# A change to a kernel

A Trainium2 kernel in Tile. Each change is traced through the code before it is run; then its result is given, and at the end why.

## The inputs

From the reference program:

~~~python
D_MODEL = 1024
BATCH = 1
SEQ = 512
DEPTH = 2
GRID_W = 64
CTX_LEN = 256
EPS = 1e-6
D_MIX = D_MODEL
A_WIDTH = D_MIX // 4
A_HEADS = 4
A_HEAD_DIM = A_WIDTH // A_HEADS
CHUNK = 128
B_WIDTH = D_MIX // 2
SSM_GROUP = 16
SSM_GROUPS = B_WIDTH // SSM_GROUP
SSM_STATE = 64
C_WIDTH = D_MIX - A_WIDTH - B_WIDTH
POOL_WINDOWS = (2, 4, 8, 16)
POOL_GROUP = C_WIDTH // len(POOL_WINDOWS)
D_IN = 2 * A_WIDTH + B_WIDTH + C_WIDTH
D_FF = ((-(-8 * D_MODEL // 3) + 255) // 256) * 256
kernel_name = "hybrid_gmlp_s5_pool_dit_prefix"
~~~

The reference program's inputs, by name, type and shape:

~~~text
x: float32 [1, 512, 1024]
c: float32 [1, 1024]
ctx: float32 [1, 256, 1024]
c_ctx: float32 [1024]
w_mod: float32 [2, 1024, 6144]
b_mod: float32 [2, 6144]
norm_mix_pre: float32 [2, 1024]
norm_mix_post: float32 [2, 1024]
norm_ffn_pre: float32 [2, 1024]
norm_ffn_post: float32 [2, 1024]
w_in: float32 [2, 1024, 1280]
w_out: float32 [2, 1024, 1024]
sgu_w: float32 [2, 4, 128, 128]
sgu_b: float32 [2, 4, 128]
ssm_lam_re: float32 [2, 2, 32, 64]
ssm_lam_im: float32 [2, 2, 32, 64]
ssm_log_dt: float32 [2, 2, 32]
ssm_b_re: float32 [2, 2, 32, 64, 16]
ssm_b_im: float32 [2, 2, 32, 64, 16]
ssm_c_re: float32 [2, 2, 32, 16, 64]
ssm_c_im: float32 [2, 2, 32, 16, 64]
ssm_d: float32 [2, 32, 16]
glu_w: float32 [2, 512, 512]
glu_b: float32 [2, 512]
pool_w: float32 [2, 4, 64, 64]
pool_scale: float32 [2, 256]
ffn_w_gate: float32 [2, 1024, 2816]
ffn_w_up: float32 [2, 1024, 2816]
ffn_w_down: float32 [2, 2816, 1024]
~~~

## The kernel

This version passes the check below. Parts that the changes do not touch are left out, as marked.

~~~python
import math
from contextlib import ExitStack
import numpy as np
import concourse.bass as bass
import concourse.tile as tile
from concourse import mybir
from concourse._compat import with_exitstack
F32 = mybir.dt.float32
F32R = mybir.dt.float32r
AF = mybir.ActivationFunctionType
ALU = mybir.AluOpType
D = 1024
SEQ = 512
CTX = 256
DEPTH = 2
D_IN = 1280
D_FF = 2816
NF = D_FF // 128
G = 32
EPS = 1e-6
POOL_WINDOWS = (2, 4, 8, 16)
NCH = 96
# ... lines 23 to 63 left out
def tile_backbone(ctx, tc, A, out, dbg=None):
    nc = tc.nc
    V, S, GP, PE = nc.vector, nc.scalar, nc.gpsimd, nc.tensor
    dma = nc.sync.dma_start
    PS = bass.MemoryType.PSUM
    cst = ctx.enter_context(tc.tile_pool(name="cst", bufs=1))
    big = ctx.enter_context(tc.tile_pool(name="big", bufs=5))
    wp = ctx.enter_context(tc.tile_pool(name="wp", bufs=2))
    q4p = ctx.enter_context(tc.tile_pool(name="q4p", bufs=8))
    sp = ctx.enter_context(tc.tile_pool(name="sp", bufs=1))
    pp = ctx.enter_context(tc.tile_pool(name="pp", bufs=4, space=PS))
    dr = ctx.enter_context(tc.tile_pool(name="dr", bufs=1, space=bass.MemoryType.DRAM))
    cnt = [0]
    def nm(s):
        cnt[0] += 1
        return f"{s}_{cnt[0]}"
    def q4(shape, dt=F32, s="q4"):
        return q4p.tile(shape, dt, tag="q4", name=nm(s))
# ... lines 82 to 90 stand in the diff
    def split(raw, hi, lo):
        S.copy(hi, raw)
        V.tensor_sub(lo, raw, hi)
    def wblock(src, shape):
        raw = wp.tile(shape, F32, tag="raw", name=nm("raw"), bufs=3)
        dma(raw, src)
        hi = wp.tile(shape, F32R, tag="whi", name=nm("whi"), bufs=2)
        lo = wp.tile(shape, F32R, tag="wlo", name=nm("wlo"), bufs=2)
        split(raw, hi, lo)
        return hi, lo
    def mm3(ps, lhi, llo, rhi, rlo, start, stop):
        PE.matmul(ps, lhi, rhi, start=start, stop=False, skip_group_check=True)
        PE.matmul(ps, lhi, rlo, start=False, stop=False, skip_group_check=True)
        PE.matmul(ps, llo, rhi, start=False, stop=stop, skip_group_check=True)
    def mm(ps, lhsT, rhs, start=True, stop=True, **k):
        PE.matmul(ps, lhsT, rhs, start=start, stop=stop, skip_group_check=True, **k)
    def bc(ap, shape):
        return ap.to_broadcast(shape)
    ident = cst.tile([128, 128], F32, name="ident")
    dma(ident, A["k_id"])
    rows = q4([16, 128], s="crows")
# ... lines 112 to 115 left out
    mask01 = cst.tile([128, 1, NCH], F32, name="mask01")
# ... lines 117 to 122 left out
    ps = aux()
    PE.transpose(ps[:, :16], rows, ident[:16, :16])
    S.activation(csil[:, :, 0], ps[:, 0:8], AF.Silu)
    S.activation(csil[:, :, 1], ps[:, 8:16], AF.Silu)
    vecT = cst.tile([128, 60], F32, name="vecT")
    cols = [cst.tile([128, 4, 2, 8], F32, name=f"cols{l}") for l in range(DEPTH)]
    def rsq(ss, n, scale):
        t = sp.tile([128, 4], F32, tag="rs1", name=nm("rs1"), bufs=4)
        r = sp.tile([128, 4], F32, tag="rs2", name=nm("rs2"), bufs=8)
# ... lines 132 to 139 stand in the diff
            mm(ps[32 * j:32 * j + 32, :256], bc(ident[0:1, 0:1], [1, 32]),
               bm[:, 256 * j:256 * j + 256], start=True, stop=False, tile_position=(0, 32 * j))
        for k in range(8):
            raw = wp.tile([128, 1024], F32, tag="raw", name=nm("wm"), bufs=3)
            dma(raw, A["w_mod"][l, k * 128:(k + 1) * 128, m * 1024:(m + 1) * 1024])
# ... lines 145 to 156 stand in the diff
        for r in range(2):
            o = cols[l][:, q, r, :].rearrange("p (j h) -> p h j", h=2)
            if npcol is None:
                V.tensor_copy(o, pv[:, :, :, r])
            else:
# ... lines 162 to 187 stand in the diff
        return ss[:, 0:1]
    def norm_tile(x, xn=None):
        if xn is None:
            xn = q4([128, 1024], s="xn")
        ss = sumsq(x, xn)
        r = rsq(ss, 1, 1.0 / D)
        V.tensor_scalar(xn, x, r[:, 0:1], None, op0=ALU.mult)
        return xn
    def to_hT(l, sub, pr, xns, hhi, hlo):
        lane = 1 if pr == 0 else 0
        for k2 in range(4):
            ps = aux()
            for kk in range(2):
                for i in range(2):
                    k = 2 * k2 + kk
                    PE.transpose(ps[:, 256 * kk + 128 * i:256 * kk + 128 * i + 128],
                                 xns[i][:, 128 * k:128 * k + 128], ident)
            for kk in range(2):
                k = 2 * k2 + kk
                h32 = sp.tile([128, 256], F32, tag="h32", name=nm("h32"), bufs=2)
                S.activation(h32, ps[:, 256 * kk:256 * kk + 256], AF.Identity,
                             scale=cols[l][:, 2 * sub, lane, k:k + 1],
                             bias=cols[l][:, 2 * sub + 1, lane, k:k + 1])
                o = (slice(None), k, slice(256 * pr, 256 * pr + 256))
                V.tensor_copy(hhi[o], h32)
                V.tensor_sub(hlo[o], h32, hhi[o])
    xd = {}
    ssm = {}
    def ssm_params():
        n = [0]
        def st(s=None):
            n[0] += 1
            return sp.tile([128, 64], F32, tag=f"pr{n[0]}", name=nm("pr"))
        ldt = sp.tile([128, 4], F32, tag="ldt", name="ldt")
        dma(ldt[:, 0:1], A["ssm_log_dt"].rearrange("l k (g o) -> (l k g) o", o=1))
        raw = q4([128, 8, 64], s="praw")
# ... lines 224 to 239 left out
        V.tensor_scalar(a, lre, dt, None, op0=ALU.mult)
        V.tensor_scalar(th, lim, dt, None, op0=ALU.mult)
        V.tensor_scalar(k, th, 1.0 / (2 * math.pi), MAGIC, op0=ALU.mult, op1=ALU.add)
        V.tensor_scalar(k, k, MAGIC, None, op0=ALU.subtract)
# ... lines 244 to 250 left out
        S.activation(sh, r, AF.Sin, scale=0.5)
# ... lines 252 to 255 left out
        V.tensor_scalar(E1, E1, 1.0, None, op0=ALU.subtract)
        h, u = W[:, 8], W[:, 9]
        V.tensor_scalar(h, a, 0.1, 1.0, op0=ALU.mult, op1=ALU.add)
# ... lines 259 to 263 left out
        V.tensor_scalar(u, u, 0.25, None, op0=ALU.is_lt)
# ... lines 265 to 267 left out
        V.tensor_scalar(ea, E1, 1.0, None, op0=ALU.add)
# ... lines 269 to 287 left out
        PT = cst.tile([128, 7, 2, G], F32, name="PT")
        for b0, b1 in ((0, 4), (4, 7)):
# ... lines 290 to 295 left out
            pv = ps[:, :128 * (b1 - b0)].rearrange("p (i l k g) -> p i l k g", l=2, k=2, g=G)
# ... lines 297 to 301 left out
        lam = {1: (PT[:, 0], PT[:, 1])}
        PW = cst.tile([128, 4, 2, G], F32, name="PW")
        UW = cst.tile([128, 7, 2, 2, G], F32, name="UW")
# ... lines 305 to 312 left out
        lam[2] = (PW[:, 0], PW[:, 1])
        lam[4] = (PW[:, 2], PW[:, 3])
        csq(lam[2], lam[1])
        csq(lam[4], lam[2])
# ... lines 317 to 319 left out
        up = [(UW[:, i, 0], UW[:, i, 1]) for i in range(7)]
        csq(up[0], (u4[:, 0], u4[:, 1]))
        for i in range(1, 7):
            csq(up[i], up[i - 1])
        r8 = PT[:, 6]
        for _ in range(3):
            V.tensor_mul(r8, r8, r8)
        ssm["lam"], ssm["q"], ssm["up"], ssm["r8"] = lam, (PT[:, 2], PT[:, 3]), up, r8
    def cmul(eng, o, a_, b_, t1, t2):
        eng.tensor_tensor(t1, a_[0], b_[0], op=ALU.mult)
        eng.tensor_tensor(t2, a_[1], b_[1], op=ALU.mult)
        eng.tensor_tensor(o[0], t1, t2, op=ALU.subtract)
        eng.tensor_tensor(t1, a_[0], b_[1], op=ALU.mult)
# ... lines 333 to 339 stand in the diff
        Bt, Ct = [], []
        for n_, s_ in enumerate(("re", "im")):
            b = bcl[:, n_].rearrange("p (g h) -> p g h", h=16)
            c = bcl[:, 2 + n_].rearrange("p (k q) -> p k q", k=2)
            for k in range(2):
                dma(b[64 * k:64 * k + 64], A[f"ssm_b_{s_}"][l, k, gs].rearrange("g p h -> p g h"))
                dma(c[:, k, :], A[f"ssm_c_{s_}"][l, k, gs].rearrange("g h p -> (g h) p"))
            Bt.append(b)
            Ct.append(c)
        def par(pair, n):
            return [bc(p[:, l, gs][:, :, None], [128, 8, n]) for p in pair]
        small = q4([128, 5, 8, 16], s="small")
# ... lines 352 to 424 stand in the diff
        K_ = dr.tile([8, 16, 240], F32, name=nm("Kd"))
# ... lines 426 to 447 stand in the diff
        dma(raw, A["sgu_w"][l].rearrange("h p q -> p h q"))
        ps = aux()
        for h in range(4):
            PE.transpose(ps[:, 128 * h:128 * h + 128], raw[:, h], ident)
        S.copy(wsT.rearrange("p h q -> p (h q)"), ps)
        pbd = cst.tile([128, 2, 128], F32, name=nm("pbd"), tag="pbd")
        V.memset(pbd, 0.0)
        for w in range(4):
# ... lines 456 to 463 stand in the diff
        bag = sp.tile([128, 4, 2], F32, tag="bag", name=nm("bag"), bufs=2)
        for h in range(4):
            V.bn_stats(bst[:, h], uv[:, 256 + 64 * h:256 + 64 * h + 64])
            V.bn_aggr(bag[:, h], bst[:, h])
        r = rsq(bag[:, :, 1], 4, 1.0)
        for h in range(4):
            V.tensor_scalar(vn[:, 64 * h:64 * h + 64], uv[:, 256 + 64 * h:256 + 64 * h + 64],
                            bag[:, h, 0:1], r[:, h:h + 1], op0=ALU.subtract, op1=ALU.mult)
        ps2 = aux()
        for h in range(4):
            mm(ps2[:, 64 * h:64 * h + 64], wsT[:, h], vn[:, 64 * h:64 * h + 64])
        for h in range(4):
            V.scalar_tensor_tensor(a_[:, 64 * h:64 * h + 64], ps2[:, 64 * h:64 * h + 64],
                                   vecT[:, 44 + 4 * l + h:45 + 4 * l + h], uv[:, 64 * h:64 * h + 64],
                                   op0=ALU.add, op1=ALU.mult)
        ps3 = aux()
        for j in range(2):
            PE.transpose(ps3[:, 128 * j:128 * j + 128], a_[:, 128 * j:128 * j + 128], ident)
        pv = ps3[:, :256].rearrange("p (j t) -> p j t", j=2)
        o = slice(128 * i, 128 * i + 128)
        S.copy(mac[:, 0, 0:2, o], pv)
        V.tensor_sub(mac[:, 1, 0:2, o], pv, mac[:, 0, 0:2, o])
    def pool_tail(l, m, n, o, pbd, mac):
        ps = aux()
        for pr in range(2):
            mm(ps[:, n * pr:n * pr + n], pbd[:, pr], m[:, n * pr:n * pr + n])
        for pr in range(2):
# ... lines 491 to 495 left out
    def mix_C_lat(l, pz, i, pbd, mac):
        q = q4([128, 1024], s="cmix")
        S.copy(q[:, 0:256], pz)
        ps = aux()
        for w in range(4):
            mm(ps[64 * (w % 2):64 * (w % 2) + 64, 128 * (w // 2):128 * (w // 2) + 128],
               q[:, 64 * w:64 * w + 64], poolL[:, w], tile_position=(0, 64 * (w % 2)))
        S.copy(q[:, 256:512], ps[:, :256])
        pool_tail(l, q[:, 256:512], 128, slice(128 * i, 128 * i + 128), pbd, mac)
    def mix_C_ctx(l, pzs, pbd, mac):
        q = q4([128, 1024], s="cmixc")
        pcs = []
        for kb in range(2):
            S.copy(q[:, 256 * kb:256 * kb + 256], pzs[kb])
            pc = q4([128, 4, 256], s="pc")
            dma(pc, A["k_pc"][kb])
            pcs.append(pc)
        ps = aux()
        for w in range(4):
            for kb in range(2):
                mm(ps[64 * (w % 2):64 * (w % 2) + 64, 256 * (w // 2):256 * (w // 2) + 256],
                   q[:, 256 * kb + 64 * w:256 * kb + 64 * w + 64], pcs[kb][:, w],
                   start=kb == 0, stop=kb == 1, tile_position=(0, 64 * (w % 2)))
# ... lines 519 to 537 stand in the diff
        U = sp.tile([128, 4, NCH], F32, tag="U", name=nm("U"), bufs=2)
        Ur = sp.tile([128, 4, NCH], F32, tag="Ur", name=nm("Ur"), bufs=1)
        S.copy(U, pv)
        S.copy(Ur[:, :, 0:32], pv[:, :, 31::-1])
        S.copy(Ur[:, :, 32:96], pv[:, :, 95:31:-1])
        Vp = []
        for i in range(2):
            ps = aux()
            vv = ps[:, :4 * NCH].rearrange("p (g c) -> p g c", g=4)
            for g in range(4):
                mm(vv[0:64, g], Et[:, 0, g, i], U[:, g], tile_position=(0, 0))
                mm(vv[64:128, g], Et[:, 1, g, i], Ur[:, g], tile_position=(0, 64))
            Vp.append(vv)
        return U, Vp, tab, Ft, Tw[0]
    def ssm_rot(l, bt, st, wk, lat_only):
        U, Vp, tab, Ft, T_ = st
        co, si = tab[:, 0], tab[:, 1]
# ... lines 555 to 564 left out
        V.tensor_tensor_scan(fl(Wr), fl(dec), fl(Wr), 0.0, op0=ALU.mult, op1=ALU.add)
        V.tensor_tensor_scan(fl(Wi), fl(dec), fl(Wi), 0.0, op0=ALU.mult, op1=ALU.add)
        Sr = sp.tile([128, 4, NCH], F32, tag="Sr", name=nm("Sr"), bufs=1)
        Si = sp.tile([128, 4, NCH], F32, tag="Si", name=nm("Si"), bufs=1)
# ... lines 569 to 582 left out
    def ssm_y(l, bt, st, SS, yq):
        U, Vp, tab, Ft, T_ = st
        Sr, Si = SS
        ps = aux()
        pv = ps.rearrange("p (g t h) -> p g t h", g=4, t=8)
        for g in range(4):
            o = ps[:96, 128 * g:128 * g + 128]
            mm(o, U[:, g], T_[:, 4 * (bt % 2) + g], start=True, stop=False)
            mm(o, Sr[:, g], Ft[:, 0, g], start=False, stop=False)
            mm(o, Si[:, g], Ft[:, 1, g], start=False, stop=True)
        S.activation(yq[:96, :, 4 * (bt % 2):4 * (bt % 2) + 4, :].rearrange("p t g h -> p g t h"),
# ... lines 594 to 600 stand in the diff
            oh = gT[:, 0, q, :].rearrange("p (c t) -> p t c", t=8)[:, 4 * hf:4 * hf + 4]
# ... lines 602 to 611 stand in the diff
        for k in range(0, 8, 2):
# ... lines 613 to 618 stand in the diff
        wk = [zslot[:, 4096 + 384 * i:4480 + 384 * i].rearrange("p (g c) -> p g c", g=4) for i in range(5)]
        for s in range(8):
            ps = acc()
# ... lines 622 to 631 stand in the diff
                hi, lo = wblock(w_in[:, k:k + 2, 0:512], [128, 2, 512])
                for kk in range(2):
                    for i in rnd:
                        o = slice(128 * i, 128 * i + 128)
# ... lines 636 to 642 stand in the diff
                if n % 2 == 0:
                    ps = acc()
                bk[i] = ps[:, 256 * (n % 2):256 * (n % 2) + 256]
            for k in range(0, 8, 4):
                hi, lo = wblock(w_in[:, k:k + 4, 1024:1280], [128, 4, 256])
                for kk in range(4):
                    for i in tiles:
                        o = slice(128 * i, 128 * i + 128)
                        mm3(bk[i], hhi[:, k + kk, o], hlo[:, k + kk, o], hi[:, kk], lo[:, kk],
                            k + kk == 0 and i % 2 == 0, k + kk == 7)
            if not lat_only:
# ... lines 654 to 673 stand in the diff
            filler(bt)
        mb = bigt([128, 2, 4, 768], F32R, "mb")
        tok0 = 256 if lat_only else 0
        nh = (768 - tok0) // 2
        glu = A["glu_w"][l].rearrange("(k p) c -> p k c", p=128)
        for mh in range(2):
            hi, lo = wblock(glu[:, :, 256 * mh:256 * mh + 256], [128, 4, 256])
            for mm_ in range(2):
                m = 2 * mh + mm_
                for h in range(2):
                    o = slice(tok0 + nh * h, tok0 + nh * h + nh)
                    ps = acc()
                    for k in range(4):
                        c_ = slice(128 * mm_, 128 * mm_ + 128)
                        mm3(ps[:, :nh], hi[:, k, c_], lo[:, k, c_], gT[:, 0, k, o], gT[:, 1, k, o],
                            k == 0, k == 3)
                    sg = q4([128, 2, 512], s="sg")
# ... lines 691 to 701 left out
    def residual(xt, halves, Gt, dst=None):
# ... lines 703 to 708 left out
        for h in range(2):
            c_ = slice(512 * h, 512 * h + 512)
            V.scalar_tensor_tensor(t[:, c_], halves[h], r[:, 0:1], Gt[:, c_], op0=ALU.mult, op1=ALU.mult)
        V.tensor_add(xt, xt, t)
        return t
    def out_proj(l, mac, mb, Gs):
        lat_only = l == DEPTH - 1
        tiles = list(range(2, 6)) if lat_only else list(range(6))
        w_out = A["w_out"][l].rearrange("(k p) c -> p k c", p=128)
        src = [(mac, 0), (mac, 1), (mb, 0), (mb, 1), (mb, 2), (mb, 3), (mac, 2), (mac, 3)]
        h2 = [bigt([128, 8, 768], F32R, "h2") for _ in range(2)]
        def run(rnd, h, pss):
            for k in range(0, 8, 2):
                hi, lo = wblock(w_out[:, k:k + 2, 512 * h:512 * h + 512], [128, 2, 512])
                for kk in range(2):
                    t_, c_ = src[k + kk]
                    for i in rnd:
# ... lines 726 to 732 stand in the diff
        for n, i in enumerate(tiles):
            m0[i] = mt[:, n]
            S.copy(m0[i], pss[i])
        half = len(tiles) // 2
        xns = {}
        for rnd in (tiles[:half], tiles[half:]):
            pss = {i: acc() for i in rnd}
            run(rnd, 1, pss)
            for i in rnd:
                xt = q4([128, 1024], s="xt")
                dma(xt, xd[i])
                t = residual(xt, (m0[i], pss[i]), Gs[1 if i < 2 else 0])
                xo = dr.tile([128, 1024], F32, name=nm("xd"))
                dma(xo, xt)
                xd[i] = xo
                xns[i] = norm_tile(xt, t)
# ... lines 749 to 760 stand in the diff
        wd = A["ffn_w_down"][l].rearrange("(f p) c -> p f c", p=128)
        act = [bigt([128, 8, 768], F32R, "act") for _ in range(2)]
        mt = bigt([128, 6, 1024], F32, "m")
# ... lines 764 to 769 stand in the diff
                pu = [acc() for _ in pieces]
                for whi, wlo, pb in ((ghi, glo, pg), (uhi, ulo, pu)):
                    for (o, n), ps in zip(pieces, pb):
                        for k in range(8):
                            mm3(ps[:, :n], whi[:, k], wlo[:, k], h2[0][:, k, o:o + n], h2[1][:, k, o:o + n],
                                k == 0, k == 7)
                for (o, n), p1, p2 in zip(pieces, pg, pu):
                    sg = q4([128, 512], s="fsg")
                    S.activation(sg[:, :n], p1[:, :n], AF.Silu)
                    V.tensor_mul(sg[:, :n], sg[:, :n], p2[:, :n])
                    S.copy(act[0][:, fl, o:o + n], sg[:, :n])
                    V.tensor_sub(act[1][:, fl, o:o + n], sg[:, :n], act[0][:, fl, o:o + n])
                filler(f)
            last = pi == 2
            def run(rnd, h, pss):
                for f in range(0, nf, 2):
                    hi, lo = wblock(wd[:, f0 + f:f0 + f + 2, 512 * h:512 * h + 512], [128, 2, 512])
                    for ff in range(2):
                        for i in rnd:
                            o = slice(128 * i, 128 * i + 128)
                            mm3(pss[i], act[0][:, f + ff, o], act[1][:, f + ff, o], hi[:, ff], lo[:, ff],
                                f + ff == 0, f + ff == nf - 1)
            def add(i, h, ps):
                d = mt[:, i, 512 * h:512 * h + 512]
                if pi == 0:
                    S.copy(d, ps)
                else:
                    V.tensor_add(d, d, ps)
# ... lines 798 to 806 stand in the diff
                    if last and h == 1:
                        xt = q4([128, 1024], s="xt")
                        dma(xt, xd[i])
                        t = residual(xt, (mt[:, i, 0:512], mt[:, i, 512:1024]), Gs[1 if i < 2 else 0])
                        if lat_only:
                            dma(out[0, 128 * (i - 2):128 * (i - 2) + 128, :], xt)
                            continue
                        xo = dr.tile([128, 1024], F32, name=nm("xd"))
                        dma(xo, xt)
                        xd[i] = xo
                        dump(f"x1_{i}", xt)
                        xnn[i] = norm_tile(xt, t)
                        if i == 1:
                            hnext.extend(bigt([128, 8, 768], F32R, "h") for _ in range(2))
                        if i % 2 == 1:
                            to_hT(l + 1, 0, i // 2, (xnn[i - 1], xnn[i]), *hnext)
    xnn = {}
    hnext = []
    xts = {}
    vrow = q4([60, 128], s="vrow")
    for n_, r0, w in (("norm_mix_pre", 0, 16), ("norm_ffn_pre", 16, 16), ("glu_b", 32, 8),
                      ("pool_scale", 40, 4), ("sgu_b", 44, 8), ("ssm_d", 52, 8)):
        a_ = A[n_]
        if n_ == "sgu_b":
            s_ = a_.rearrange("l h q -> (l h) q")
        elif n_ == "ssm_d":
            s_ = a_.rearrange("l (b g) h -> (l b) (g h)", b=4)
        else:
            s_ = a_.rearrange("l (k p) -> (l k) p", p=128)
        dma(vrow[r0:r0 + w], s_)
    ps = aux()
    PE.transpose(ps[:, :60], vrow, ident[:60, :60])
    V.tensor_copy(vecT, ps[:, :60])
# ... lines 840 to 901 stand in the diff
        "ffn_w_gate", "ffn_w_up", "ffn_w_down"]
_OUTS = [((1, 512, 1024), "float32")]
def kernel(**inputs):
    import concourse.bacc as _bacc
    from concourse.bass_utils import run_bass_kernel_spmd as _run
    nc = _bacc.Bacc("TRN2", target_bir_lowering=False, num_devices=1)
    arrays, args = {}, {}
    named = {n: np.ascontiguousarray(inputs[n]) for n in _INS}
    named.update(host_consts())
# ... lines 911 to 915 left out
    for i, (shape, dtype) in enumerate(_OUTS):
        dt = mybir.dt.from_np(np.dtype(dtype))
        outs.append(nc.dram_tensor(f"out_{i}_dram", shape, dt, kind="ExternalOutput").ap())
# ... lines 919 to 922 left out
~~~

## The check

Each version is built for the chip and then run in the instruction-level simulator with its race detector on. The run must end, and the outputs must be finite and agree with the reference within bounds. A version can fail by a data race, a semaphore race, a deadlock, NaN or inf, wrong values, a read of memory that it has not written, or a refusal by the build. The simulator fills memory that was never written with NaN and refuses most reads of bytes that still belong to an earlier tile. Tile gives a tile its slot at its first write; tiles of one tag take their slots in the order in which the code first writes them, while other ready work may be reordered; a deadlock over slots is found when the kernel is built. The race detector takes semaphore waits and drains, with what follows from them, as order. Queue order serves between TensorE's matmuls and transposes, except in the row-tile case below; on another engine it does not order a compute instruction's write after an earlier compute instruction's read, whatever the distance. It also counts as data races, when nothing orders them, two engines on one PSUM bank and 32-partition quadrant, reads included; two matmuls from different row tiles of one tiling mode into one bank and quadrant; and two Pool instructions in which different Q7 cores both read or both write the same 16 partitions, the cores being counted from each operand's start partition. A wait on an engine's compute instruction covers its earlier compute instructions. Most reads of SBUF or PSUM bytes last written under another tensor's name are refused, padding included.

## Change 1, to the kernel above

~~~diff
--- before.py
+++ after.py
@@ -82,9 +82,13 @@
     def bigt(shape, dt, s="big"):
         return big.tile(shape, dt, tag="big", name=nm(s))
     def acc():
-        return pp.tile([128, 512], F32, tag="acc", bufs=4, name=nm("acc"))
+        return pp.tile([128, 512], F32, tag="acc", bufs=3, name=nm("acc"))
     def aux():
-        return pp.tile([128, 512], F32, tag="aux", bufs=4, name=nm("aux"))
+        return pp.tile([128, 512], F32, tag="aux", bufs=3, name=nm("aux"))
+    def prt():
+        return pp.tile([128, 512], F32, tag="pr", bufs=1, name=nm("pr"))
+    def mdt():
+        return pp.tile([128, 512], F32, tag="md", bufs=1, name=nm("md"))
     def dump(key, ap):
         if dbg is not None and key in dbg:
             dma(dbg[key], ap)
@@ -132,8 +136,8 @@
         GP.tensor_scalar(t[:, :n], ss, scale, EPS, op0=ALU.mult, op1=ALU.add)
         GP.tensor_tensor(r[:, :n], t[:, :n], bc(mhalf, [128, n]), op=ALU.pow)
         return r
-    def mod_rows(l, m):
-        ps = aux()
+    def mod_rows(l, m, res):
+        ps = mdt()
         bm = wp.tile([1, 1024], F32, tag="raw", name=nm("bm"), bufs=3)
         dma(bm, A["b_mod"][l:l + 1, m * 1024:(m + 1) * 1024])
         for j in range(4):
@@ -145,12 +149,16 @@
             for j in range(4):
                 mm(ps[32 * j:32 * j + 32, :256], csil[:, k, :], raw[:, 256 * j:256 * j + 256],
                    start=False, stop=k == 7, tile_position=(0, 32 * j))
+            if k % 2 == 1:
+                yield
         M = sp.tile([128, 256], F32, tag="M", name=nm("M"), bufs=2)
         S.copy(M, ps[:, :256])
-        return M
+        res.append(M)
     def mod_cols(l, m, q, npcol):
-        M = mod_rows(l, m)
-        ps = aux()
+        res = []
+        yield from mod_rows(l, m, res)
+        M = res[0]
+        ps = mdt()
         for h in range(2):
             PE.transpose(ps[:, 128 * h:128 * h + 128], M[:, 128 * h:128 * h + 128], ident)
         pv = ps[:, :256].rearrange("p (h j r) -> p h j r", h=2, j=4)
@@ -162,26 +170,29 @@
                 V.scalar_tensor_tensor(o, pv[:, :, :, r], 1.0,
                                        vecT[:, npcol:npcol + 8].rearrange("p (j h) -> p h j", h=2),
                                        op0=ALU.add, op1=ALU.mult)
-    def mod_G(l, m, which, lanes):
-        M = mod_rows(l, m)
-        npost = q4([1, 1024], s="npost")
-        dma(npost, A["norm_mix_post" if which == 0 else "norm_ffn_post"][l:l + 1, :])
+        yield
+    gd = {}
+    def mod_G(l, m):
+        res = []
+        yield from mod_rows(l, m, res)
+        g_ = dr.tile([2, 4, 256], F32, name=nm("gd"))
+        for r in range(2):
+            dma(g_[r], res[0][r:128:32, :])
+        gd[l, m] = g_
+        yield
+    def load_G(l, m, lanes):
+        nb = q4([128, 1024], s="nb")
+        w = A["norm_mix_post" if m == 2 else "norm_ffn_post"]
+        dma(nb, w[l:l + 1, :].to_broadcast([128, 1024]))
         Gs = {}
         for r in lanes:
             Gs[r] = q4([128, 1024], s="G")
-        for h in range(2):
-            for r in lanes:
-                ps = aux()
-                for jj in range(2):
-                    j = 2 * h + jj
-                    mm(ps[:, 256 * jj:256 * jj + 256], bc(ident[:, 32 * j + r:32 * j + r + 1], [128, 128]), M)
-                S.copy(Gs[r][:, 512 * h:512 * h + 512], ps)
-            ps = aux()
-            mm(ps, bc(ident[0:1, 0:1], [1, 128]), npost[:, 512 * h:512 * h + 512])
-            for r in lanes:
-                g = Gs[r][:, 512 * h:512 * h + 512]
-                V.tensor_mul(g, g, ps)
+            dma(Gs[r], gd[l, m][r:r + 1].rearrange("r j c -> r (j c)").to_broadcast([128, 1024]))
+            V.tensor_mul(Gs[r], Gs[r], nb)
         return Gs
+    def drain(g):
+        for _ in g:
+            pass
     def sumsq(x, junk):
         ss = sp.tile([128, 4], F32, tag="ss", name=nm("ss"), bufs=8)
         S.activation(junk, x, AF.Square, accum_out=ss[:, 0:1])
@@ -333,7 +344,7 @@
         eng.tensor_tensor(t2, a_[1], b_[0], op=ALU.mult)
         eng.tensor_tensor(o[1], t1, t2, op=ALU.add)
     Ed, Fd, Kd, Td = {}, {}, {}, {}
-    def ssm_block(l, blk, engX, engY, engT):
+    def ssm_block(l, blk):
         g0 = 8 * blk
         gs = slice(g0, g0 + 8)
         bcl = q4([128, 4, 128], s="bcl")
@@ -352,73 +363,81 @@
         bbar = (small[:, 0], small[:, 1])
         nbim = small[:, 2]
         Cc = (small[:, 3], small[:, 4])
-        tmpx = q4([128, 2, 8, 64], s="tmpx")
-        def tmps(t, n):
-            return t[:, 0, :, :n], t[:, 1, :, :n]
-        cmul(engX, bbar, (Bt[0], Bt[1]), par(ssm["q"], 16), *tmps(tmpx, 16))
+        tmp = q4([128, 2, 8, 64], s="tmp")
+        def tmps(n):
+            return tmp[:, 0, :, :n], tmp[:, 1, :, :n]
+        def sl(T, a_, b_):
+            return [t[:, :, a_:b_, :].rearrange("p g m h -> p g (m h)") for t in T]
+        def flat(t):
+            return t.rearrange("p g m h -> p (g m h)")
+        lam = ssm["lam"]
+        cmul(V, bbar, (Bt[0], Bt[1]), par(ssm["q"], 16), *tmps(16))
         V.tensor_scalar(nbim, bbar[1], -1.0, None, op0=ALU.mult)
-        ps = aux()
+        ps = prt()
         for i in range(2):
             PE.transpose(ps[:, 128 * i:128 * i + 128], bcl[:, 2 + i], ident)
-        for i in range(2):
-            S.copy(Cc[i], ps[:, 128 * i:128 * i + 128].rearrange("p (g h) -> p g h", h=16))
+        S.copy(small[:, 3:5], ps[:, :256].rearrange("p (i g h) -> p i g h", i=2, h=16))
         X = [q4([128, 8, 8, 16], s="X") for _ in range(2)]
         for i in range(2):
             S.copy(X[i][:, :, 0, :], bbar[i])
-        def sl(T, a_, b_):
-            return [t[:, :, a_:b_, :].rearrange("p g m h -> p g (m h)") for t in T]
-        lam = ssm["lam"]
-        cmul(engX, sl(X, 1, 2), sl(X, 0, 1), par(lam[1], 16), *tmps(tmpx, 16))
-        cmul(engX, sl(X, 2, 4), sl(X, 0, 2), par(lam[2], 32), *tmps(tmpx, 32))
-        cmul(engX, sl(X, 4, 8), sl(X, 0, 4), par(lam[4], 64), *tmps(tmpx, 64))
+        yield
+        cmul(V, sl(X, 1, 2), sl(X, 0, 1), par(lam[1], 16), *tmps(16))
+        cmul(V, sl(X, 2, 4), sl(X, 0, 2), par(lam[2], 32), *tmps(32))
+        yield
+        cmul(V, sl(X, 4, 8), sl(X, 0, 4), par(lam[4], 64), *tmps(64))
+        yield
+        Xr = [q4([128, 8, 8, 16], s="Xr") for _ in range(2)]
+        for i in range(2):
+            S.copy(Xr[i][0:64], X[i][0:64, :, ::-1, :])
         for hb in range(2):
-            bt = 2 * blk + hb
-            Et = q4([128, 2, 4, 2, 64], s="Et")
-            for i in range(2):
-                ps = aux()
-                for gg in range(4):
-                    PE.transpose(ps[:, 128 * gg:128 * gg + 128],
-                                 X[i][:, 4 * hb + gg].rearrange("p m h -> p (m h)"), ident)
-                S.copy(Et[:, :, :, i, :].rearrange("p k g q -> p g k q"),
-                       ps.rearrange("p (g k q) -> p g k q", g=4, k=2))
-            E_ = dr.tile([128, 2, 512], F32, name=nm("Ed"))
-            Ed[l, bt] = E_
-            for m in range(8):
-                dma(E_[16 * (7 - m):16 * (7 - m) + 16, 0], Et[16 * m:16 * m + 16, 0].rearrange("p g i q -> p (g i q)"))
-            dma(E_[:, 1], Et[:, 1].rearrange("p g i q -> p (g i q)"))
-        tmpy = q4([128, 2, 8, 64], s="tmpy")
+            Et = q4([128, 2, 512], s="Et")
+            for k, T in ((0, Xr), (1, X)):
+                rows = slice(64 * k, 64 * k + 64)
+                ps = prt()
+                for i in range(2):
+                    for gg in range(4):
+                        o = 64 * (2 * gg + i)
+                        PE.transpose(ps[:, o:o + 64],
+                                     T[i][rows, 4 * hb + gg].rearrange("p m h -> p (m h)"), ident[rows, rows])
+                S.copy(Et[:, k], ps)
+            E_ = dr.tile([128, 1024], F32, name=nm("Ed"))
+            Ed[l, 2 * blk + hb] = E_
+            dma(E_, Et.rearrange("p k c -> p (k c)"))
+        yield
         Y = [q4([128, 8, 8, 16], s="Y") for _ in range(2)]
-        cmul(engY, sl(Y, 0, 1), Cc, par(lam[1], 16), *tmps(tmpy, 16))
-        cmul(engY, sl(Y, 1, 2), sl(Y, 0, 1), par(lam[1], 16), *tmps(tmpy, 16))
-        cmul(engY, sl(Y, 2, 4), sl(Y, 0, 2), par(lam[2], 32), *tmps(tmpy, 32))
-        cmul(engY, sl(Y, 4, 8), sl(Y, 0, 4), par(lam[4], 64), *tmps(tmpy, 64))
+        cmul(V, sl(Y, 0, 1), Cc, par(lam[1], 16), *tmps(16))
+        cmul(V, sl(Y, 1, 2), sl(Y, 0, 1), par(lam[1], 16), *tmps(16))
+        cmul(V, sl(Y, 2, 4), sl(Y, 0, 2), par(lam[2], 32), *tmps(32))
+        yield
+        cmul(V, sl(Y, 4, 8), sl(Y, 0, 4), par(lam[4], 64), *tmps(64))
         Fb = [q4([128, 8, 8, 16], s="Fb") for _ in range(2)]
+        F_ = dr.tile([128, 2, 1024], F32, name=nm("Fd"))
+        Fd[l, blk] = F_
         for i in range(2):
             S.copy(Fb[i][64:128], Y[i][64:128, :, ::-1, :])
-        for hb in range(2):
-            bt = 2 * blk + hb
-            F_ = dr.tile([128, 2, 512], F32, name=nm("Fd"))
-            Fd[l, bt] = F_
-            for i in range(2):
-                dma(F_[0:64, i], Y[i][0:64, 4 * hb:4 * hb + 4].rearrange("p g m h -> p (g m h)"))
-                dma(F_[64:128, i], Fb[i][64:128, 4 * hb:4 * hb + 4].rearrange("p g m h -> p (g m h)"))
-        ps, psb = aux(), aux()
-        pf = ps[:, :256].rearrange("p (g c) -> p g c", g=2)
-        pb = psb[:, :224].rearrange("p (g c) -> p g c", g=2)
-        for j in range(4):
-            jr = slice(32 * j, 32 * j + 32)
-            g2 = slice(2 * j, 2 * j + 2)
-            for i in range(2):
-                lh = (bbar[0], nbim)[i][:, g2, :].rearrange("p g h -> p (g h)")
-                st = dict(start=i == 0, stop=i == 1)
-                mm(pf[jr, :, 0:16], lh, Cc[i][:, g2, :], start=i == 0, stop=False, tile_position=(0, 32 * j))
-                mm(pf[jr, :, 16:128], lh[0:64], Y[i][0:64, g2, 0:7, :].rearrange("p g m h -> p g (m h)"),
-                   start=False, stop=i == 1, tile_position=(0, 32 * j))
-                mm(pb[jr], lh[64:128], Fb[i][64:128, g2, 1:8, :].rearrange("p g m h -> p g (m h)"),
-                   tile_position=(64, 32 * j), **st)
+            dma(F_[0:64, i], flat(Y[i][0:64]))
+            dma(F_[64:128, i], flat(Fb[i][64:128]))
+        yield
         kl = q4([128, 2, 240], s="klag")
-        S.copy(kl[:, :, 112:240], pf)
-        S.copy(kl[:, :, 0:112], pb)
+        for half in range(2):
+            ps = prt()
+            n = (128, 112)[half]
+            pv = ps[:, :2 * n].rearrange("p (g c) -> p g c", g=2)
+            for j in range(4):
+                jr = slice(32 * j, 32 * j + 32)
+                g2 = slice(2 * j, 2 * j + 2)
+                for i in range(2):
+                    lh = (bbar[0], nbim)[i][:, g2, :].rearrange("p g h -> p (g h)")
+                    if half == 0:
+                        mm(pv[jr, :, 0:16], lh, Cc[i][:, g2, :], start=i == 0, stop=False,
+                           tile_position=(0, 32 * j))
+                        mm(pv[jr, :, 16:128], lh[0:64],
+                           Y[i][0:64, g2, 0:7, :].rearrange("p g m h -> p g (m h)"),
+                           start=False, stop=i == 1, tile_position=(0, 32 * j))
+                    else:
+                        mm(pv[jr], lh[64:128], Fb[i][64:128, g2, 1:8, :].rearrange("p g m h -> p g (m h)"),
+                           start=i == 0, stop=i == 1, tile_position=(64, 32 * j))
+            S.copy(kl[:, :, 112:240] if half == 0 else kl[:, :, 0:112], pv)
         dcol = 52 + 4 * l + blk
         V.scalar_tensor_tensor(kl[:, :, 112:128], dmask, vecT[:, dcol:dcol + 1], kl[:, :, 112:128],
                                op0=ALU.mult, op1=ALU.add)
@@ -426,22 +445,26 @@
         Kd[l, blk] = K_
         for g in range(8):
             dma(K_[g], kl[16 * g:16 * g + 16, g % 2, :])
+        yield
         Tt = [q4([128, 8, NCH], s="Tt") for _ in range(2)]
-        tmpt = q4([128, 2, 8, 64], s="tmpt")
         up = ssm["up"]
         V.memset(Tt[0][:, :, 0:1], 1.0)
         V.memset(Tt[1][:, :, 0:1], 0.0)
         n = 1
         for i in range(7):
             w = min(n, NCH - n)
-            cmul(engT, [t[:, :, n:n + w] for t in Tt], [t[:, :, 0:w] for t in Tt], par(up[i], w),
-                 *tmps(tmpt, w))
+            cmul(V, [t[:, :, n:n + w] for t in Tt], [t[:, :, 0:w] for t in Tt], par(up[i], w), *tmps(w))
             n += w
-        for hb in range(2):
-            T_ = dr.tile([128, 2, 4 * NCH], F32, name=nm("Td"))
-            Td[l, 2 * blk + hb] = T_
-            for i in range(2):
-                dma(T_[:, i], Tt[i][:, 4 * hb:4 * hb + 4].rearrange("p g c -> p (g c)"))
+            if i == 4:
+                yield
+        T_ = dr.tile([128, 2, 8 * NCH], F32, name=nm("Td"))
+        Td[l, blk] = T_
+        for i in range(2):
+            dma(T_[:, i], Tt[i].rearrange("p g c -> p (g c)"))
+        yield
+    def ssm_prep(l):
+        for blk in range(4):
+            yield from ssm_block(l, blk)
     def load_small(l):
         wsT = cst.tile([128, 4, 128], F32, name=nm("wsT"), tag="wsT")
         raw = q4([128, 4, 128], s="sgu")
@@ -456,8 +479,7 @@
             o = 64 * (w % 2)
             dma(pbd[o:o + 64, w // 2, o:o + 64], A["pool_w"][l, w])
         return wsT, pbd
-    def mix_A(l, ps, i, wsT, mac):
-        q = q4([128, 1024], s="amix")
+    def mix_A(l, ps, i, wsT, mac, q):
         uv, vn, a_ = q[:, 0:512], q[:, 512:768], q[:, 768:1024]
         S.activation(uv, ps, AF.Gelu_apprx_tanh)
         bst = sp.tile([128, 4, 6], F32, tag="bst", name=nm("bst"), bufs=2)
@@ -519,19 +541,20 @@
         S.copy(q[:, 512:1024], ps)
         pool_tail(l, q[:, 512:1024], 256, slice(0, 256), pbd, mac)
     def ssm_UV(l, bt, zB, Tw):
+        blk, hb = bt // 2, bt % 2
         Et = q4([128, 2, 4, 2, 64], s="E")
-        dma(Et.rearrange("p k g i q -> p k (g i q)"), Ed[l, bt])
-        if bt % 2 == 0:
+        dma(Et.rearrange("p k g i q -> p (k g i q)"), Ed[l, bt])
+        if hb == 0:
             T_ = q4([128, 8, 128], s="T")
             for s in range(8):
-                dma(T_[16 * s:16 * s + 16], Kd[l, bt // 2][:, :, 16 * (7 - s):16 * (7 - s) + 128]
+                dma(T_[16 * s:16 * s + 16], Kd[l, blk][:, :, 16 * (7 - s):16 * (7 - s) + 128]
                     .rearrange("g h c -> h g c"))
             Tw[0] = T_
         tab = q4([128, 2, 4, NCH], s="tab")
-        dma(tab.rearrange("p i g c -> p i (g c)"), Td[l, bt])
+        dma(tab.rearrange("p i g c -> p i (g c)"), Td[l, blk][:, :, 4 * NCH * hb:4 * NCH * hb + 4 * NCH])
         Ft = q4([128, 2, 4, 128], s="F")
-        dma(Ft.rearrange("p i g c -> p i (g c)"), Fd[l, bt])
-        ps = aux()
+        dma(Ft.rearrange("p i g c -> p i (g c)"), Fd[l, blk][:, :, 512 * hb:512 * hb + 512])
+        ps = prt()
         pv = ps[:, :4 * NCH].rearrange("p (g c) -> p g c", g=4)
         for g in range(4):
             PE.transpose(pv[:, g], zB[:96, 4 * bt + g], ident[:96, :96])
@@ -594,7 +617,7 @@
                      pv[:96], AF.Gelu_apprx_tanh)
     def ssm_gT(q, yq, gT):
         for hf in range(2):
-            ps = aux()
+            ps = prt()
             pv = ps[:, :4 * NCH].rearrange("p (t c) -> p t c", t=4)
             for tt in range(4):
                 PE.transpose(pv[:, tt], yq[:96, 4 * hf + tt].rearrange("p g h -> p (g h)"), ident[:96, :96])
@@ -602,10 +625,15 @@
             ol = gT[:, 1, q, :].rearrange("p (c t) -> p t c", t=8)[:, 4 * hf:4 * hf + 4]
             S.copy(oh, pv)
             V.tensor_sub(ol, pv, oh)
-    def mixing(l, hhi, hlo, filler):
-        lat_only = l == DEPTH - 1
-        tiles = range(2, 6) if lat_only else range(6)
-        nt = len(tiles)
+    bg = []
+    def bgstep(n):
+        while bg and n > 0:
+            try:
+                next(bg[0])
+                n -= 1
+            except StopIteration:
+                bg.pop(0)
+    def load_wB(l):
         w_in = A["w_in"][l].rearrange("(k p) c -> p k c", p=128)
         wbh = bigt([128, 8, 512], F32R, "wbh")
         wbl = bigt([128, 8, 512], F32R, "wbl")
@@ -613,6 +641,12 @@
             raw = wp.tile([128, 2, 512], F32, tag="raw", name=nm("raw"), bufs=3)
             dma(raw, w_in[:, k:k + 2, 512:1024])
             split(raw, wbh[:, k:k + 2], wbl[:, k:k + 2])
+        return wbh, wbl
+    def mixing(l, hhi, hlo, wbh, wbl, filler):
+        lat_only = l == DEPTH - 1
+        tiles = range(2, 6) if lat_only else range(6)
+        nt = len(tiles)
+        w_in = A["w_in"][l].rearrange("(k p) c -> p k c", p=128)
         wsT, pbd = load_small(l)
         zslot = bigt([128, 6144], F32, "zslot")
         zB = zslot[:, 0:4096].rearrange("p (g s h) -> p g s h", g=G, s=8)
@@ -622,10 +656,11 @@
             for k in range(8):
                 mm3(ps[:96], hhi[:, k, s:768:8], hlo[:, k, s:768:8], wbh[:, k], wbl[:, k], k == 0, k == 7)
             S.copy(zB[:96, :, s, :], ps[:96].rearrange("p (g h) -> p g h", h=16))
+            bgstep(2)
         zBf = zB.rearrange("p g s h -> p g (s h)")
         dump(f"zB{l}", zslot[:96, 0:4096])
         mac = bigt([128, 2, 4, 768], F32R, "mac")
-        gT = bigt([128, 2, 4, 768], F32R, "gT")
+        ast = bigt([128, 6, 1024], F32, "ast")
         def fill_A(rnd):
             pss = {i: acc() for i in rnd}
             for k in range(0, 8, 2):
@@ -636,7 +671,7 @@
                         mm3(pss[i], hhi[:, k + kk, o], hlo[:, k + kk, o], hi[:, kk], lo[:, kk],
                             k + kk == 0, k + kk == 7)
             for i in rnd:
-                mix_A(l, pss[i], i, wsT, mac)
+                mix_A(l, pss[i], i, wsT, mac, ast[:, i])
         def fill_C():
             bk = {}
             for n, i in enumerate(tiles):
@@ -654,20 +689,29 @@
                 mix_C_ctx(l, [bk[0], bk[1]], pbd, mac)
             for i in range(2, 6):
                 mix_C_lat(l, bk[i], i, pbd, mac)
-        fills = [lambda: fill_A(range(2, 6)), fill_C]
-        if not lat_only:
-            fills.insert(1, lambda: fill_A(range(0, 2)))
+        if lat_only:
+            fills = [lambda: fill_A((2, 3)), lambda: fill_A((4, 5)), fill_C]
+        else:
+            fill_A(range(3))
+            bgstep(6)
+            fill_A(range(3, 6))
+            bgstep(6)
+            fill_C()
+            bgstep(100)
+            fills = []
         Tw = [None]
         st = ssm_UV(l, 0, zBf, Tw)
-        yq = None
+        yq = gT = None
         for bt in range(8):
-            if bt in (0, 2, 4) and fills:
+            if fills:
                 fills.pop(0)()
             SS = ssm_rot(l, bt, st, wk, lat_only)
             nst = ssm_UV(l, bt + 1, zBf, Tw) if bt < 7 else None
             if bt % 2 == 0:
                 yq = q4([128, 8, 8, 16], s="yq")
             ssm_y(l, bt, st, SS, yq)
+            if bt == 1:
+                gT = bigt([128, 2, 4, 768], F32R, "gT")
             if bt % 2 == 1:
                 ssm_gT(bt // 2, yq, gT)
             st = nst
@@ -726,7 +770,7 @@
                         o = slice(128 * i, 128 * i + 128)
                         mm3(pss[i], t_[:, 0, c_, o], t_[:, 1, c_, o], hi[:, kk], lo[:, kk],
                             k + kk == 0, k + kk == 7)
-        pss = {i: (acc() if n < 4 else aux()) for n, i in enumerate(tiles)}
+        pss = {i: (acc() if n < 3 else aux()) for n, i in enumerate(tiles)}
         run(tiles, 0, pss)
         m0 = {}
         mt = bigt([128, 6, 512], F32, "m0")
@@ -749,12 +793,11 @@
                 if i % 2 == 1:
                     to_hT(l, 1, i // 2, (xns[i - 1], xns[i]), *h2)
         return h2
-    def ffn(l, h2, filler, Gs_f):
+    def ffn(l, h2, filler):
         lat_only = l == DEPTH - 1
         tiles = list(range(2, 6)) if lat_only else list(range(6))
         nt = len(tiles)
         tok0 = 256 if lat_only else 0
-        pieces = [(256, 512)] if lat_only else [(0, 384), (384, 384)]
         parts = [(0, 8), (8, 8), (16, 6)]
         wg = A["ffn_w_gate"][l].rearrange("(k p) c -> p k c", p=128)
         wu = A["ffn_w_up"][l].rearrange("(k p) c -> p k c", p=128)
@@ -764,6 +807,10 @@
         for pi, (f0, nf) in enumerate(parts):
             for f in range(f0, f0 + nf):
                 fl = f - f0
+                if not lat_only:
+                    pieces = [(0, 512), (512, 256)]
+                else:
+                    pieces = [(256, 256), (512, 256)] if f < 2 else [(256, 512)]
                 ghi, glo = wblock(wg[:, :, 128 * f:128 * f + 128], [128, 8, 128])
                 uhi, ulo = wblock(wu[:, :, 128 * f:128 * f + 128], [128, 8, 128])
                 pg = [acc() for _ in pieces]
@@ -798,9 +845,9 @@
             rounds = [(tiles, 0), (tiles, 1)]
             if last:
                 rounds = [(tiles, 0), (tiles[:nt // 2], 1), (tiles[nt // 2:], 1)]
-                Gs = Gs_f()
+                Gs = load_G(l, 5, (0,) if lat_only else (0, 1))
             for rnd, h in rounds:
-                pss = {i: (acc() if n < 4 else aux()) for n, i in enumerate(rnd)}
+                pss = {i: (acc() if n < 3 else aux()) for n, i in enumerate(rnd)}
                 run(rnd, h, pss)
                 for i in rnd:
                     add(i, h, pss[i])
@@ -840,62 +887,71 @@
     dma(dmask, A["k_dm"])
     dma(mask01, A["k_m01"][:, None, :])
     dma(poolL, A["k_pl"])
-    ssm_params()
     hh = [bigt([128, 8, 768], F32R, "h") for _ in range(2)]
-    mod_cols(0, 0, 1, None)
-    mod_cols(0, 1, 0, 0)
+    xns = bigt([128, 6, 1024], F32, "xns")
     erc = q4([128, 2, 512], s="erc")
     ert, ect = erc[0:8, 0], erc[:, 1]
     dma(ert, A["k_er"])
     dma(ect, A["k_ec"])
+    for i in range(6):
+        xt = q4([128, 1024], s="xt")
+        if i < 2:
+            dma(xt, A["ctx"][0, 128 * i:128 * i + 128, :])
+            xd[i] = A["ctx"][0, 128 * i:128 * i + 128, :]
+        else:
+            t = i - 2
+            dma(xt, A["x"][0, 128 * t:128 * t + 128, :])
+            ps = aux()
+            for hf in range(2):
+                mm(ps[64 * hf:64 * hf + 64], bc(ident[0:8, 2 * t + hf:2 * t + hf + 1], [8, 64]), ert,
+                   tile_position=(0, 64 * hf))
+            V.tensor_add(xt[:, 0:512], xt[:, 0:512], ps)
+            V.tensor_add(xt[:, 512:1024], xt[:, 512:1024], ect)
+            xo = dr.tile([128, 1024], F32, name=nm("xd"))
+            dma(xo, xt)
+            xd[i] = xo
+        norm_tile(xt, xns[:, i])
+    drain(mod_cols(0, 0, 1, None))
+    drain(mod_cols(0, 1, 0, 0))
+    ssm_params()
+    wB = load_wB(0)
     for pr in range(3):
-        xns = []
-        for i in (2 * pr, 2 * pr + 1):
-            xt = q4([128, 1024], s="xt")
-            if pr == 0:
-                dma(xt, A["ctx"][0, 128 * i:128 * i + 128, :])
-                xd[i] = A["ctx"][0, 128 * i:128 * i + 128, :]
-            else:
-                t = i - 2
-                dma(xt, A["x"][0, 128 * t:128 * t + 128, :])
-                ps = aux()
-                for hf in range(2):
-                    mm(ps[64 * hf:64 * hf + 64], bc(ident[0:8, 2 * t + hf:2 * t + hf + 1], [8, 64]), ert,
-                       tile_position=(0, 64 * hf))
-                V.tensor_add(xt[:, 0:512], xt[:, 0:512], ps)
-                V.tensor_add(xt[:, 512:1024], xt[:, 512:1024], ect)
-                xo = dr.tile([128, 1024], F32, name=nm("xd"))
-                dma(xo, xt)
-                xd[i] = xo
-            xns.append(norm_tile(xt))
-        to_hT(0, 0, pr, xns, *hh)
-    for blk in range(4):
-        ssm_block(0, blk, V, GP, GP)
+        to_hT(0, 0, pr, (xns[:, 2 * pr], xns[:, 2 * pr + 1]), *hh)
+    bg.append(ssm_prep(0))
+    bgstep(2)
     dump("hhi", hh[0].rearrange("p k t -> p (k t)").bitcast(F32))
     dump("hlo", hh[1].rearrange("p k t -> p (k t)").bitcast(F32))
     for l in range(DEPTH):
         lat_only = l == DEPTH - 1
         lanes = (0,) if lat_only else (0, 1)
-        G1 = {}
+        mods = [mod_cols(0, 3, 3, None), mod_cols(0, 4, 2, 16), mod_G(0, 2)] if l == 0 else []
         def mfill(bt):
-            if bt == 4:
-                mod_cols(l, 3, 3, None)
-            if bt == 5:
-                mod_cols(l, 4, 2, 16 + 8 * l)
-            if bt == 7:
-                G1.update(mod_G(l, 2, 0, lanes))
-        mac, mb = mixing(l, hh[0], hh[1], mfill)
-        h2 = out_proj(l, mac, mb, G1)
+            if mods and bt in (1, 3, 5):
+                drain(mods.pop(0))
+        mac, mb = mixing(l, hh[0], hh[1], *wB, mfill)
+        h2 = out_proj(l, mac, mb, load_G(l, 2, lanes))
+        if l == 0:
+            bg.append(mod_G(0, 5))
+            prep = ssm_prep(1)
+            mods2 = [mod_cols(1, 0, 1, None), mod_cols(1, 1, 0, 8), mod_cols(1, 3, 3, None),
+                     mod_cols(1, 4, 2, 24), mod_G(1, 2), mod_G(1, 5)]
+            def both():
+                for g in mods2:
+                    for _ in g:
+                        next(prep, None)
+                        yield
+                for _ in prep:
+                    yield
+            bg.append(both())
         def filler(f):
-            if l == 0:
-                if f in (3, 7, 11, 15):
-                    ssm_block(1, (f - 3) // 4, GP, GP, GP)
-                if f == 18:
-                    mod_cols(1, 0, 1, None)
-                if f == 20:
-                    mod_cols(1, 1, 0, 8)
-        ffn(l, h2, filler, lambda: mod_G(l, 5, 1, lanes))
-        hh = hnext
+            if f >= 1:
+                bgstep(2)
+            if f == NF - 1:
+                bgstep(1000)
+        ffn(l, h2, filler)
+        if l == 0:
+            hh = hnext
+            wB = load_wB(1)
 _INS = ["x", "c", "ctx", "c_ctx", "w_mod", "b_mod", "norm_mix_pre", "norm_mix_post", "norm_ffn_pre",
         "norm_ffn_post", "w_in", "w_out", "sgu_w", "sgu_b", "ssm_lam_re", "ssm_lam_im", "ssm_log_dt",
         "ssm_b_re", "ssm_b_im", "ssm_c_re", "ssm_c_im", "ssm_d", "glu_w", "glu_b", "pool_w", "pool_scale",
~~~

### Trace

1. The diff, in order.
 - PSUM tags: `acc` and `aux` go from 4 to 3 buffers; `pr` and `md` are new with 1 each.
 - `mod_rows`, `mod_cols` and `mod_G` become generators; `mod_G` writes DRAM `gd`, and `load_G` broadcasts it back.
 - `ssm_block` is a generator, all on `V`, with one `tmp`; new `Xr`, new layouts of `Ed`, `Fd`, `Td`, and `prt` in place of `aux`.
 - `mix_A` works in `ast[:, i]`; `ssm_UV` and `ssm_gT` use `prt`.
 - `mixing` takes `wbh`/`wbl`, steps `bg`, and allocates `ast` early and `gT` at bt 1.
 - `out_proj` and `ffn` take 3 `acc` and then `aux`; `pieces` changes.
 - The prologue holds `xns` in `big`; the main loop queues the generators.

2. PSUM space: 3+3+1+1 = 8 tiles of 512 fp32, one 2 KiB bank each, so exactly 8 banks. `cst`, `sp` and `wp` gain no SBUF tag; `ast` and `xns` are 6·1024·4 = 24 KiB, equal to the `h` tile's 8·768·4.

3. Does `acc` with 3 slots starve the gate/up phase? At l=0 `pieces` has two entries, so `pg` and `pu` make four tiles. First writes go pg0, pg1, pu0, pu1. pu1 needs a released slot. pg0's only reader is `S.activation(sg[:, :n], p1[:, :n], AF.Silu)`, which depends on pg0's matmuls and a q4 slot, not on pu1. That activation stands later in the code but is ready work and may be scheduled earlier; it frees pg0 for pu1. There is no cycle. At l=1, f<2 has the same shape; later f needs two tiles.

4. Other `acc`/`aux` demand. `fill_A(range(3))` holds 3; `fill_C` at l=0 holds one per pair, 3. `out_proj` takes 3+3, then rounds of 3 on `acc`, leaving `aux` for `to_hT`. For `aux` in the SSM loop: `Vp` holds 2, and at l=1 `mix_A` adds `ps2`, then `ps3` after `ps2` is read, so 3. After `ssm_rot` consumes `Vp`, the next `ssm_UV` holds 2 and `ssm_y` takes 1, again 3. The omitted rotation lines are not judged.

5. Single slots `pr` and `md`. Every `prt` tile is copied out before a `yield`. `md` is held across yields in `mod_rows`, so another mod generator in the meantime would block. At l=0 `bgstep(100)` empties `bg` (36 yields in all) before bt 0, so `drain(mods.pop(0))` at bt 1, 3, 5 meets no suspended user. In `both()` the mods run one after another, beside only `prep`, which uses `pr`. The second `mdt()` in `mod_cols` follows `S.copy(M, ps[:, :256])`. Closed.

6. `big`, 5 slots. Prologue: xns, wbh, wbl, h, h = 5. `zslot` needs xns, whose last reads are the transposes in `to_hT`. `mac` and `ast` take wbh and wbl after the s loop. At l=1, `gT` is first written at bt=1 while `fill_C` (bt=2) still needs h, h; live are h, h, zslot, mac, ast. `ast` has its last access in `fill_A((4, 5))`, popped at the start of bt=1, so its slot frees. Then `mb` takes an h slot. In `ffn`, h2, h2, act, act, m are 5; `hnext` is written after the last gate/up and takes the h2 slots. `load_wB(1)` writes after act's last use.

7. `q4`, 8 slots. In `ssm_block` the peak is small, tmp, X×2, Xr×2 and rotating Et×2 = 8. At `fill_C`, steps taken are 2+16+12 = 30, with 9 yields per block: block 3 after its third yield, holding small, tmp, X, X = 4. `mix_C_ctx` adds cmixc and two pc, 7, and pc is released by the matmuls before `pool_tail`. In `ffn` the fullest suspension is small, tmp, Y×2, Fb×2 = 6, with two left for `fsg`. The SSM loop at bt=1 holds T, tab, F, yq plus E, T, tab, F = 8. It fits.

8. Values of E. `Xr[i][0:64]` holds X with m reversed; row 16m'+h of the transpose is X[7-m'], which is where the removed DMAs `E_[16 * (7 - m)...]` put it. Column 64·(2·gg+i)+q is the (g i q) order read by `ssm_UV`. Only rows 0:64 of Xr are read, and those are written. `Fd` slices 512·hb cover 4 groups of 128; `Td` slices 384·hb cover 4·96. `small[:, 3:5]` receives i=2, g=8, h=16: 256 values.

9. Row tiles. The transposes on `rows` = 0:64 and 64:128 use different row tiles and the one `pr` bank. Between them `S.copy(Et[:, k], ps)` reads the first tile, and the second tile's first write waits for that release. The same holds for the klag halves: half 0 at row 0, half 1 at row 64, with a copy in between. Within half 0 the first `start=True` clears the quadrant, and columns 16:128 overwrite and then add, which fits the Trainium skill's PSUM page on `has_written` bits.

10. Is the transpose starting at partition 64 legal? Input [64,128], identity `ident[64:128, 64:128]` [64,64], output [128,64]. Shapes agree and both operands start at 64. No `tile_position` is given. The Trainium skill's TensorE page asks the position to match the start partitions; whether the builder derives it is not printed. This remains a doubt, not a shown fault.

11. `mod_G`: `res[0][r:128:32, :]` picks rows r, 32+r, 64+r, 96+r, the rows the removed one-hot matmuls picked. Only dim 0 steps partitions, which the skill's DMA rule allows. `gd[0,2]` is written by bt 5, before `load_G(0, 2)`; `gd[0,5]`, `gd[1,2]` and `gd[1,5]` are complete when f=21 calls `bgstep(1000)`, before the last part's `load_G`. The broadcast reads DRAM tiles written under the same name. `cols[1]` and layer 1's SSM tables are finished there too.

12. Token pieces: (0,512),(512,256) cover 768; (256,256),(512,256) cover 256..768, as (256,512) does. Each output fits a bank.

13. Weighing: the slot counts are tight but each closes, layouts agree, and bank reuse is ordered by tile releases. The riskiest new access is the partition-64 transpose into the single `pr` bank; `S.copy(Et[:, k], ps)` closes its ordering, with only the default tile position in doubt. The forecast is that the version passes.

Verdict before the run: it passes the check (chance of passing: 77 in 100).

### Result

The version passed the check.

## Why change 1 passed

A near version deadlocked:

~~~text
DeadlockException: Deadlock detected!
Tile Sr_1410_10055 (needed by I-10057, InstMemset from kernel.py::593) is waiting for a slot of tag 'Sr' of pool 'sp' (bufs=1); all of that tag's slots are held by Sr_1372_9841.
Tile Si_1411_10056 (needed by I-10059, InstMemset from kernel.py::593) is waiting for a slot of tag 'Si' of pool 'sp' (bufs=1); all of that tag's slots are held by Si_1373_9842.
Tile whi_521_3523 (needed by I-3525, InstTensorCopy from kernel.py::96) is waiting for a slot of tag 'whi' of pool 'wp' (bufs=2); all of that tag's slots are held by whi_515_3439, whi_518_3481.
[cut]
~~~

From that version to this one:

~~~diff
--- before.py
+++ after.py
@@ -771,5 +771,5 @@
                         mm3(pss[i], t_[:, 0, c_, o], t_[:, 1, c_, o], hi[:, kk], lo[:, kk],
                             k + kk == 0, k + kk == 7)
-        pss = {i: (acc() if n < 4 else aux()) for n, i in enumerate(tiles)}
+        pss = {i: (acc() if n < 3 else aux()) for n, i in enumerate(tiles)}
         run(tiles, 0, pss)
         m0 = {}
@@ -848,5 +848,5 @@
                 Gs = load_G(l, 5, (0,) if lat_only else (0, 1))
             for rnd, h in rounds:
-                pss = {i: (acc() if n < 4 else aux()) for n, i in enumerate(rnd)}
+                pss = {i: (acc() if n < 3 else aux()) for n, i in enumerate(rnd)}
                 run(rnd, h, pss)
                 for i in rnd:
~~~

`acc` drops to `bufs=3`, so the riskiest places are those that keep more than three partial sums open at once. In `out_proj`, `run(tiles, 0, pss)` loops over `k` outside and over tiles inside, and each `S.copy(m0[i], pss[i])` needs its tile's last matmul. At l=0 six tiles are open together. The line `acc() if n < 3 else aux()` gives three to `acc` and three to `aux`; at l=1 the four tiles split 3 and 1. The down projection in `ffn` has the same form.

With `n < 4` the fourth `acc` tile is first written at the first `kk`. Its slot can free only when an earlier tile is copied, and that tile still needs matmuls with later weight blocks. The near version's message fits: `whi_521_3523` waits while `whi_515_3439` and `whi_518_3481` stay held, likely because their matmuls cannot finish. The `Sr` and `Si` waits are likely downstream. No printed line names `acc`, and the message is cut, so the link rests on the two lines that differ.

The gate/up phase also writes four `acc` tiles, but pg0 is complete and readable by its Silu before pu1 is needed, so a slot frees. The deciding rule comes from the code and the slot rule stated under The check: a tile takes its slot at first write, in code order within a tag.

The trace in hindsight. The forecast was right. Step 4 decided it: "`out_proj` takes 3+3, then rounds of 3 on `acc`". It did not walk the `ffn` down rounds, which have the same 3+3 (3+1 at l=1). Recounted and correct: 8 banks, 9 yields per block and 36 in all, 30 steps before `fill_C`, five `big` slots in the prologue. 

The result settles the doubt of step 10 (the builder accepts the transpose at partition 64) and the slot counts of steps 3, 6 and 7. Step 4 left the rotation lines unjudged, and step 7's 8-slot count also leans on when `tab` is released, in those left-out lines. How the chip runs it: not run.

To carry over. When a PSUM tag loses buffers, recount at each call site the tiles open together before any can be read, and check that thresholds such as `n < 3` match the new `bufs`. Where the contraction loop is outside the tile loop, all of them are open at once.
